# Recalibrated cost model of the list scheduler, earlier priority for weight and activation loads in the dense pipeline, and pair-matrix stores issued from the scalar engine's DMA queue

A Trainium2 kernel in Tile, reviewed for correctness before it was run.

## The reference

~~~python
import jax, jax.numpy as jnp
from jax import lax
import numpy as np
D_MODEL = 1024
BATCH = 1
SEQ = 1024
DEPTH = 2
GRID_W = 64
CTX_LEN = 256
HEAD_DIM = 64
BRANCH_W = D_MODEL // 4
MIX_W = 4 * BRANCH_W
H_A = BRANCH_W // HEAD_DIM
G_D = BRANCH_W // HEAD_DIM
QKV_CONV = 3
SHORT_CONV = 3
CONF_CONV = 31
GDN_CHUNK = 64
GDN_CHUNK_LOG2 = 6
MLP_CHUNK = 128
EPS = 1e-6
A_COLS = 3 * BRANCH_W + 4 * H_A
B_COLS = 3 * BRANCH_W
C_COLS = 2 * BRANCH_W
D_COLS = 2 * BRANCH_W
IN_COLS = A_COLS + B_COLS + C_COLS + D_COLS + MIX_W
kernel_name = 'hybrid_parallel_group_flow_block'
def rmsnorm(x, g):
    xf = x.astype(jnp.float32)
    y = xf * lax.rsqrt(jnp.mean(xf * xf, axis=-1, keepdims=True) + EPS)
    return (y * g.astype(jnp.float32)).astype(x.dtype)
def layernorm(x, g, b):
    xf = x.astype(jnp.float32)
    mu = jnp.mean(xf, axis=-1, keepdims=True)
    xc = xf - mu
    var = jnp.mean(xc * xc, axis=-1, keepdims=True)
    y = xc * lax.rsqrt(var + EPS) * g.astype(jnp.float32) + b.astype(jnp.float32)
    return y.astype(x.dtype)
def l2norm(x):
    return x * lax.rsqrt(jnp.sum(x * x, axis=-1, keepdims=True) + EPS)
def dwconv(x, w):
    k = w.shape[0]
    return lax.conv_general_dilated(
        x, w[:, None, :].astype(x.dtype), window_strides=(1,),
        padding=[(k // 2, k // 2)], dimension_numbers=('NWC', 'WIO', 'NWC'),
        feature_group_count=x.shape[-1])
def to_col_major(x):
    bsz, t, ch = x.shape
    rows = t // GRID_W
    return x.reshape(bsz, rows, GRID_W, ch).transpose(0, 2, 1, 3).reshape(bsz, t, ch)
def from_col_major(x):
    bsz, t, ch = x.shape
    rows = t // GRID_W
    return x.reshape(bsz, GRID_W, rows, ch).transpose(0, 2, 1, 3).reshape(bsz, t, ch)
def gdn_chunked(q, k, v, g, beta, s0):
    bsz, t, h, dk = q.shape
    n = t // GDN_CHUNK
    def chunks(a):
        a = a.reshape((bsz, n, GDN_CHUNK) + a.shape[2:])
        return jnp.moveaxis(a, 3, 2)
    qc, kc, vc, gc, bc = (chunks(a) for a in (q, k, v, g, beta))
    gcum = jnp.cumsum(gc, axis=-1)
    idx = jnp.arange(GDN_CHUNK)
    incl = idx[:, None] >= idx[None, :]
    strict = idx[:, None] > idx[None, :]
    decay = jnp.exp(jnp.where(incl, gcum[..., :, None] - gcum[..., None, :], -jnp.inf))
    kb = kc * bc[..., None]
    lmat = -jnp.where(strict, jnp.einsum('bnhid,bnhjd->bnhij', kb, kc) * decay, 0.0)
    tinv = jnp.eye(GDN_CHUNK, dtype=jnp.float32) + lmat
    power = lmat
    for _ in range(GDN_CHUNK_LOG2 - 1):
        power = power @ power
        tinv = tinv + tinv @ power
    u = tinv @ (vc * bc[..., None])
    w = tinv @ (kb * jnp.exp(gcum)[..., None])
    attn = jnp.einsum('bnhid,bnhjd->bnhij', qc, kc) * decay
    qg = qc * jnp.exp(gcum)[..., None]
    kdec = kc * jnp.exp(gcum[..., -1:] - gcum)[..., None]
    glast = jnp.exp(gcum[..., -1])
    def step(s, xs):
        qg_i, kdec_i, u_i, w_i, attn_i, gl_i = xs
        v_new = u_i - w_i @ s
        o_i = qg_i @ s + attn_i @ v_new
        s = s * gl_i[..., None, None] + jnp.einsum('bhcd,bhce->bhde', kdec_i, v_new)
        return s, o_i
    xs = tuple(jnp.moveaxis(a, 1, 0) for a in (qg, kdec, u, w, attn, glast))
    s_fin, o = lax.scan(step, s0, xs)
    o = o.transpose(1, 0, 3, 2, 4).reshape(bsz, t, h, -1)
    return o, s_fin
def gdn_bidir(pa, s0_f, s0_b, conv_w, a_log, dt_bias):
    bsz, t, _ = pa.shape
    qkv = jax.nn.silu(dwconv(pa[..., :3 * BRANCH_W], conv_w)).astype(jnp.float32)
    q, k, v = (a.reshape(bsz, t, H_A, HEAD_DIM) for a in jnp.split(qkv, 3, axis=-1))
    q = l2norm(q) * (HEAD_DIM ** -0.5)
    k = l2norm(k)
    ab = pa[..., 3 * BRANCH_W:A_COLS].astype(jnp.float32).reshape(bsz, t, 4, H_A)
    g = -jnp.exp(a_log.astype(jnp.float32)) * jax.nn.softplus(ab[:, :, :2] + dt_bias.astype(jnp.float32))
    beta = jax.nn.sigmoid(ab[:, :, 2:])
    o_f, s_f = gdn_chunked(q, k, v, g[:, :, 0], beta[:, :, 0], s0_f)
    rev = lambda a: jnp.flip(a, axis=1)
    o_b, s_b = gdn_chunked(rev(q), rev(k), rev(v), rev(g[:, :, 1]), rev(beta[:, :, 1]), s0_b)
    return (o_f + rev(o_b)).astype(pa.dtype), s_f, s_b
def spatial_gate(u, v, w_s, b_s):
    bsz, t, _ = v.shape
    n = t // MLP_CHUNK
    vv = v.reshape(bsz, n, MLP_CHUNK, G_D, HEAD_DIM)
    mixed = jnp.einsum('gpq,bnqgd->bnpgd', w_s, vv) + b_s.T[None, None, :, :, None]
    return u * mixed.reshape(bsz, t, BRANCH_W)
def mixer_output(o_a, p, gdn_norm_g, short_conv_w, conf_conv_w, conf_conv_b, conf_ln_g,
                 conf_ln_b, smlp_ln_g, smlp_ln_b, smlp_w, smlp_b, w_out):
    bsz, t, _ = p.shape
    y_a = rmsnorm(o_a, gdn_norm_g).reshape(bsz, t, BRANCH_W)
    off = A_COLS
    b_gate, c_gate, x_in = jnp.split(p[..., off:off + B_COLS], 3, axis=-1)
    y_b = b_gate * dwconv(c_gate * x_in, short_conv_w)
    off += B_COLS
    glu_a, glu_b = jnp.split(p[..., off:off + C_COLS], 2, axis=-1)
    z = dwconv(glu_a * jax.nn.sigmoid(glu_b), conf_conv_w) + conf_conv_b
    y_c = jax.nn.silu(layernorm(z, conf_ln_g, conf_ln_b))
    off += C_COLS
    u, v = jnp.split(p[..., off:off + D_COLS], 2, axis=-1)
    y_d = spatial_gate(u, layernorm(v, smlp_ln_g, smlp_ln_b), smlp_w, smlp_b)
    y = jnp.concatenate([y_a, y_b, y_c, y_d], axis=-1) * jax.nn.silu(p[..., IN_COLS - MIX_W:])
    return y @ w_out
def setup_inputs(seed: int = 0) -> dict:
    key = jax.random.key(seed)
    ks = jax.random.split(key, 24)
    nrm = lambda k, s, sc: jax.random.normal(k, s, jnp.float32) * sc
    dt = jnp.exp(jax.random.uniform(ks[9], (DEPTH, 2, H_A), jnp.float32, np.log(1e-3), np.log(1e-1)))
    return {
        'x': nrm(ks[0], (BATCH, SEQ, D_MODEL), 1.0),
        'c': nrm(ks[1], (BATCH, D_MODEL), 1.0),
        'ctx': nrm(ks[2], (BATCH, CTX_LEN, D_MODEL), 1.0),
        'c_ctx': nrm(ks[3], (D_MODEL,), 1.0),
        'norm_g': 1.0 + nrm(ks[4], (DEPTH, D_MODEL), 0.05),
        'w_ada': nrm(ks[5], (DEPTH, D_MODEL, 3 * D_MODEL), 0.5 * D_MODEL ** -0.5),
        'b_ada': nrm(ks[6], (DEPTH, 3 * D_MODEL), 0.02),
        'w_in': nrm(ks[7], (DEPTH, D_MODEL, IN_COLS), D_MODEL ** -0.5),
        'qkv_conv_w': nrm(ks[8], (DEPTH, QKV_CONV, 3 * BRANCH_W), QKV_CONV ** -0.5),
        'a_log': jnp.log(jax.random.uniform(ks[10], (DEPTH, 2, H_A), jnp.float32, 1.0, 16.0)),
        'dt_bias': dt + jnp.log(-jnp.expm1(-dt)),
        'gdn_norm_g': 1.0 + nrm(ks[11], (DEPTH, HEAD_DIM), 0.05),
        'short_conv_w': nrm(ks[12], (DEPTH, SHORT_CONV, BRANCH_W), SHORT_CONV ** -0.5),
        'conf_conv_w': nrm(ks[13], (DEPTH, CONF_CONV, BRANCH_W), CONF_CONV ** -0.5),
        'conf_conv_b': nrm(ks[14], (DEPTH, BRANCH_W), 0.02),
        'conf_ln_g': 1.0 + nrm(ks[15], (DEPTH, BRANCH_W), 0.05),
        'conf_ln_b': nrm(ks[16], (DEPTH, BRANCH_W), 0.02),
        'smlp_ln_g': 1.0 + nrm(ks[17], (DEPTH, BRANCH_W), 0.05),
        'smlp_ln_b': nrm(ks[18], (DEPTH, BRANCH_W), 0.02),
        'smlp_w': nrm(ks[19], (DEPTH, G_D, MLP_CHUNK, MLP_CHUNK), MLP_CHUNK ** -0.5),
        'smlp_b': 1.0 + nrm(ks[20], (DEPTH, G_D, MLP_CHUNK), 0.02),
        'w_out': nrm(ks[21], (DEPTH, MIX_W, D_MODEL), MIX_W ** -0.5),
        'final_g': 1.0 + nrm(ks[22], (D_MODEL,), 0.05),
    }
def reference(x, c, ctx, c_ctx, norm_g, w_ada, b_ada, w_in, qkv_conv_w, a_log, dt_bias,
              gdn_norm_g, short_conv_w, conf_conv_w, conf_conv_b, conf_ln_g, conf_ln_b,
              smlp_ln_g, smlp_ln_b, smlp_w, smlp_b, w_out, final_g):
    bsz = x.shape[0]
    xc = ctx
    silu_c = jax.nn.silu(c)
    silu_cc = jax.nn.silu(c_ctx)
    s_zero = jnp.zeros((bsz, H_A, HEAD_DIM, HEAD_DIM), jnp.float32)
    for l in range(DEPTH):
        last = l == DEPTH - 1
        mod = silu_c @ w_ada[l] + b_ada[l]
        shift, scale, gate = jnp.split(mod[:, None, :], 3, axis=-1)
        mod_c = silu_cc @ w_ada[l] + b_ada[l]
        shift_c, scale_c, gate_c = jnp.split(mod_c, 3, axis=-1)
        h = rmsnorm(x, norm_g[l]) * (1.0 + scale) + shift
        hc = rmsnorm(xc, norm_g[l]) * (1.0 + scale_c) + shift_c
        col_major = l % 2 == 1
        if col_major:
            h = to_col_major(h)
        p = h @ w_in[l]
        pc = hc @ (w_in[l][:, :A_COLS] if last else w_in[l])
        o_ctx, s_f, s_b = gdn_bidir(pc[..., :A_COLS], s_zero, s_zero, qkv_conv_w[l], a_log[l], dt_bias[l])
        o_lat, _, _ = gdn_bidir(p[..., :A_COLS], s_f, s_b, qkv_conv_w[l], a_log[l], dt_bias[l])
        y = mixer_output(o_lat, p, gdn_norm_g[l], short_conv_w[l], conf_conv_w[l], conf_conv_b[l],
                         conf_ln_g[l], conf_ln_b[l], smlp_ln_g[l], smlp_ln_b[l], smlp_w[l],
                         smlp_b[l], w_out[l])
        if col_major:
            y = from_col_major(y)
        x = x + gate * y
        if not last:
            yc = mixer_output(o_ctx, pc, gdn_norm_g[l], short_conv_w[l], conf_conv_w[l], conf_conv_b[l],
                              conf_ln_g[l], conf_ln_b[l], smlp_ln_g[l], smlp_ln_b[l], smlp_w[l],
                              smlp_b[l], w_out[l])
            xc = xc + gate_c * yc
    return rmsnorm(x, final_g)
_drawn_inputs = setup_inputs
def setup_inputs(seed=0):
    import zlib
    import numpy as np
    out = dict(_drawn_inputs(seed))
    spreads = {}
    factors = {'ctx': 5.823,
     'c_ctx': 8.0,
     'gdn_norm_g': 7.727,
     'conf_conv_b': 8.0,
     'conf_ln_g': 8.0,
     'conf_ln_b': 8.0,
     'smlp_ln_g': 7.716,
     'smlp_ln_b': 8.0,
     'smlp_b': 8.0}
    for name, (base, spread) in spreads.items():
        noise = np.random.default_rng([zlib.crc32(name.encode()), seed]).standard_normal(out[name].shape)
        drawn = base * np.exp(spread * noise) if base else spread * noise
        out[name] = __import__('jax').numpy.asarray(drawn.astype(out[name].dtype))
    for name, factor in factors.items():
        out[name] = (out[name] * factor).astype(out[name].dtype)
    return out
~~~

## The kernel before

This version passed the check below.

Parts that the change does not touch are left out, as marked.

~~~python
import heapq
import math
from contextlib import ExitStack
import concourse.bass as bass
import concourse.tile as tile
from concourse import mybir
from concourse._compat import with_exitstack
F32 = mybir.dt.float32
F32R = mybir.dt.float32r
AF = mybir.ActivationFunctionType
ALU = mybir.AluOpType
PSUM = bass.MemoryType.PSUM
DRAM = bass.MemoryType.DRAM
P = 128
D = 1024
KC = D // P
SEQ = 1024
CTX = 256
DEPTH = 2
GRID_W = 64
GRID_H = SEQ // GRID_W
IN_COLS = 3600
NH = 4
HD = 64
CH = 32
EPS = 1e-6
COL_Q, COL_K, COL_V, COL_AB = 0, 256, 512, 768
COL_BG, COL_CG, COL_XI = 784, 1040, 1296
COL_GA, COL_GB = 1552, 1808
COL_U, COL_VD = 2064, 2320
COL_GATE = 2576
UB = 2176
PV_NG, PV_BA, PV_QKV, PV_SC, PV_CF, PV_CB, PV_LG, PV_LB, PV_GN = 0, 8, 24, 42, 48, 110, 112, 114, 116
PV_N = 117
TWO = {"ss", "rs", "rt", "bs", "v1"}
TC, G = 64, 4
CAPS = {"u": 11, "b": 6, "g": 2, "w": 2, "r": 2}
AHEAD_SCAN, AHEAD_GDN, AHEAD_INV, AHEAD_CONV, AHEAD_H, AHEAD_SPLIT = 800, 300, 0, 600, 0, 600
LOAD, ONLY, TAU = 2.5, 3, 6
WIN, DENSE, TDENSE = 4096 / 1200, 0.4, 4
STEP = (1.2, 1.4, 1.5)
FIRST = 6
UNITS = 1
ORDER1 = "cAcTAccAAtaagaaagsasddddbbbbbbbb"
ORDER = "CCAAAAAACCGGDDDDSSBBcBcBBcBBcBtaaaaasagsgddddbbbbbbbb"
PIECES = ((0, 512), (512, 256), (768, 256))
class Op:
    __slots__ = ("area", "alts", "eng", "fn", "cost", "prio", "deps", "users", "tiles", "ready", "ready_from", "need", "finish", "start",
                 "dma", "mode")
class Engine:
    def __init__(self, prog, name, real):
        self.prog, self.name, self.real = prog, name, real
    def __getattr__(self, method):
        f = getattr(self.real, method)
        return lambda *a, **k: self.prog.record(self.name, method, f, a, k)
class Program:
    LAT = {("PE", "PE"): 0.0, ("PE", "ACT"): 0.2, ("PE", "DVE"): 0.2, ("PE", "POOL"): 0.2, ("DVE", "DVE"): 0.13,
# ... lines 58 to 60 left out
    TABLE = {"Silu": "S", "Exp": "E", "Ln": "L", "Sqrt": "R"}
    def __init__(self, nc):
        self.nc = nc
        self.ops, self.slots, self.hist, self.tileops, self.bufs = [], {}, {}, {}, {}
        self.masks, self.boost, self.joined = {}, 0, None
        self.quads = False
        self.tensor, self.vector = Engine(self, "PE", nc.tensor), Engine(self, "DVE", nc.vector)
        self.scalar, self.gpsimd = Engine(self, "ACT", nc.scalar), Engine(self, "POOL", nc.gpsimd)
        self.sync = Engine(self, "SP", nc.sync)
    def own(self, tile, key, bufs):
        self.slots[tile.name] = key
        self.bufs[key] = bufs
        return tile
    def region(self, a):
# ... lines 75 to 81 left out
        if r is None:
            off += sum(st * (n - 1) for st, n in pat if st < 0)
            p0, f0 = divmod(off, fs)
            p1, m = p0, 1
            for st, n in sorted((abs(st), n) for st, n in pat):
                if st >= fs:
                    p1 += st // fs * (n - 1)
                elif st == 1:
                    m = (1 << n) - 1
                elif st:
                    acc = 0
                    for i in range(n):
                        acc |= m << (st * i)
                    m = acc
            r = self.masks[key] = (p0, p1 + 1, m << f0)
        return r
    @staticmethod
    def cols(a):
        n = 1
        for s in a.shape[1:]:
            n *= s
        return n
    def estimate(self, eng, method, out, ins, args, kw):
        acc = kw.get("accum_out") is not None
        n = max(self.cols(out), max([self.cols(x) for x in ins[:1]] or [0]))
        ps = any(str(x.space) == "MemoryType.PSUM" or bass.MemoryType.PSUM in str(x.space) for x in ins)
        ptr = sum(1 for x in ins if self.cols(x) == 1) if n > 1 else 0
        if eng == "PE":
            if method == "transpose":
                return 0.12
            lhsT, rhs = ins[0], ins[1]
            n, m, k = self.cols(rhs), self.cols(lhsT), lhsT.shape[0]
            if "r" in str(rhs.dtype).split("float32")[-1]:
                return max(0.107, n / 2400.0 + 0.0133)
            if m <= 64 or k <= 64:
                return max(0.116, 0.01 + n * 4 / 2400.0) / (4 if self.quads else self.side_by_side(k, m))
            return max(0.214, n * 4 / 2400.0) if n > 16 else 0.4
        if eng == "ACT":
            return (0.051 if ps else 0.093) + n / 1200.0 + 0.093 * (ptr + acc)
        if eng == "DVE":
            if method == "reciprocal":
                return 0.07 + n * 0.00625
            if method in ("tensor_scalar", "tensor_copy") and not ps:
                return 0.069 + n / 1920.0 + 0.06 * ptr
            return 0.069 + n / 960.0 + 0.06 * ptr
        if method == "memset":
            return 0.036 + n * 0.00083
        return 0.15 + n * 0.0021
    @staticmethod
    def side_by_side(k, m):
        return max(P // (32 if k <= 32 else 64 if k <= 64 else P), P // (32 if m <= 32 else 64 if m <= 64 else P))
    def either(self, *calls):
        alts = []
        for e, method, args, kw in calls:
            alts.append((getattr(self, e), method, args, kw))
        self.add([(g.name, m, getattr(g.real, m), a, k) for g, m, a, k in alts])
    def join(self):
        return len(self.ops) - 1
    def record(self, eng, method, f, args, kw):
        self.add([(eng, method, f, args, kw)])
    def add(self, calls):
        isap = lambda x: hasattr(x, "ap") and hasattr(x, "offset")
        eng, method, f, args, kw = calls[0]
        aps = lambda args, kw: ([args[0]] + ([kw["accum_out"]] if kw.get("accum_out") is not None else []),
                                [x for x in args[1:] if isap(x)] +
                                [v for k, v in kw.items() if k != "accum_out" and isap(v)])
        outs, ins = aps(args, kw)
        op = Op()
        i = len(self.ops)
        op.prio, op.users, op.ready, op.need, op.finish = i + self.boost, [], 0.0, 0, None
        op.alts, op.dma, op.area, op.mode = {}, 0.0, 0.0, None
        if eng == "PE":
            side = lambda x: 32 if x <= 32 else 64 if x <= 64 else P
            op.mode, op.area = (P, P), 1.0
            if method != "transpose":
                k, m = side(ins[0].shape[0]), side(self.cols(ins[0]))
                op.mode, op.area = (k, m), k * m / (P * P) * self.side_by_side(k, m)
        if eng == "SP":
            n = args[0].size() if callable(args[0].size) else args[0].size
            run = min(x.ap[-1][1] if x.ap[-1][0] == 1 else 1 for x in (args[0], args[1]))
            op.dma = n * 4 / 360e3 * (1.0 if run >= 128 else 2.0)
        for e, m, fn, ar, k in calls:
            table = None
            if e == "ACT" and m == "activation":
                func = ar[2] if len(ar) > 2 else k.get("func")
                table = self.TABLE.get(str(func).split(".")[-1])
            o, n = aps(ar, k)
            cost = 0.475 if e == "SP" else self.estimate(e, m, o[0], n, ar, k)
            op.alts[e] = ((lambda fn=fn, ar=ar, k=k: fn(*ar, **k)), cost, table)
        deps, tiles = set(), set()
        for w, aps in ((False, ins), (True, outs)):
            for a in aps:
                name = a.name
                if bass.MemoryType.PSUM in str(a.space):
                    m = self.region(a)[2]
                    lo, hi = ((m & -m).bit_length() - 1) // 512, (m.bit_length() - 1) // 512
                    reg = (0, 128, (2 << hi) - (1 << lo))
                elif name in self.slots or bass.MemoryType.DRAM in str(a.space):
                    if name not in self.slots and not name.startswith(self.DRAM_OWN):
                        continue
                    reg = self.region(a)
                else:
                    continue
                if name in self.slots:
                    tiles.add(name)
                h = self.hist.setdefault(name, [])
                keep = []
                for e in h:
                    j, jw, (p0, p1, m) = e
                    if j == i:
                        keep.append(e)
                        continue
                    hit = p0 < reg[1] and reg[0] < p1 and (m & reg[2])
                    if hit and (w or jw):
                        deps.add(j)
                        if w and reg[0] <= p0 and p1 <= reg[1] and not (m & ~reg[2]):
                            continue
                    keep.append(e)
                keep.append((i, w, reg))
                self.hist[name] = keep
        if self.joined is not None and eng == "PE":
            deps.add(self.joined)
            self.joined = None
        op.deps, op.tiles = deps, sorted(tiles)
        for t in tiles:
            self.tileops.setdefault(t, []).append(i)
        self.ops.append(op)
    DRAM_OWN = ("x1", "xs", "ylat", "yctx", "gd", "zd", "zb", "at", "grow")
    def schedule(self):
# ... lines 211 to 213 left out
        for t, l in sorted(self.tileops.items(), key=lambda kv: kv[1][0]):
            k = self.slots[t]
            queues.setdefault(k, []).append(t)
            left[t] = len(l)
        for q in queues.values():
            q.reverse()
        for i, op in enumerate(ops):
            op.need = len(op.deps) + len(op.tiles)
            op.start = None
            for j in op.deps:
                ops[j].users.append(i)
        engs = ("PE", "ACT", "DVE", "POOL", "SP")
        free = {e: 0.0 for e in engs}
        busy = dict(free)
# ... lines 228 to 231 left out
        def enable(i):
            op = ops[i]
            if op.need == 0:
                for e in op.alts:
                    r = 0.0
                    for j, lat in op.ready_from:
                        r = max(r, lat[e] if isinstance(lat, dict) else lat)
                    heapq.heappush(future[e], (max(op.ready, r), op.prio, i))
# ... lines 240 to 248 left out
        for op in ops:
            op.ready_from = []
        for i, op in enumerate(ops):
            enable(i)
# ... lines 253 to 256 left out
        while len(order) < len(ops):
# ... lines 258 to 287 left out
            op = ops[i]
            fn, cost, tb = op.alts[e]
            if len(op.alts) > 1:
                def finish(x):
                    idle = max(0.0, t - free[x])
                    ahead = any(ops[k].start is None and (q < op.prio or len(ops[k].alts) == 1) for q, k in avail[x])
                    u = busy[x] * math.exp(-idle / TAU)
                    return max(free[x], t) + op.alts[x][1] * (1 + ONLY * ahead + LOAD * u * u)
                other = min(finish(x) for x in op.alts if x != e)
                if other < finish(e) - 0.05:
                    heapq.heappush(fu, (t + 0.2, op.prio, i))
                    if not av:
                        free[e] = max(free[e], t + 0.01)
                    continue
            if tb and tb != table:
                cost += 1.28
                table = tb
            if e == "PE":
                if op.mode != mode:
                    cost += 0.1
                mode = op.mode
                if not warm:
                    cost *= 2
                a, b = t, t + cost
                recent = recent * math.exp((lastpe - b) / TDENSE) + op.area * (1 - math.exp(-cost / TDENSE))
                lastpe = b
                while True:
                    edge = (win + 1) * WIN
                    if b < edge:
                        act += (b - max(a, win * WIN)) * op.area
                        break
                    if a < edge:
                        act += (edge - max(a, win * WIN)) * op.area
                    warm = act > (0.35 if warm else 0.645) * WIN
                    act, win = 0.0, win + 1
            op.start, op.eng, op.fn, op.cost = t, e, fn, cost
            busy[e] = 1 - (1 - busy[e] * math.exp((free[e] - t) / TAU)) * math.exp(-cost / TAU)
            free[e] = t + cost
            if e == "SP":
                dma_free = max(dma_free, t + 1.1) + op.dma
                op.finish = dma_free + 0.95
            else:
                op.finish = t + cost
            order.append(i)
            for u in op.users:
                o = ops[u]
                o.ready_from.append((i, op.finish if e == "SP" else
                                     {x: op.finish + (0.12 if x == "SP" else self.LAT[e, x]) for x in o.alts}))
                o.need -= 1
                enable(u)
            for tl in op.tiles:
                left[tl] -= 1
                if left[tl] == 0:
                    k = self.slots[tl]
                    heapq.heappush(freed[k], max(ops[j].finish for j in self.tileops[tl]) + 0.1)
                    grant(k)
        self.span = max(op.finish for op in ops)
        for i in order:
            ops[i].fn()
class Weave:
    def __init__(self):
        self.t, self.k = 0.0, 0
        self.threads, self.due, self.flags = [], [], set()
    def spawn(self, prio, gen, delay=0.0):
        self.k += 1
        self.threads.append([prio, self.k, gen, self.t + delay, None])
        self.threads.sort(key=lambda a: a[:2])
    def later(self, dt, fn):
        self.k += 1
        heapq.heappush(self.due, (self.t + dt, self.k, fn))
    def flush_one(self):
        heapq.heappop(self.due)[2]()
    def flag(self, name):
# ... lines 361 to 393 left out
class Block:
    def __init__(self, es, tc, ins, out, dbg=None):
        self.tc, self.nc, self.i, self.out = tc, Program(tc.nc), ins, out
        pool = lambda name, bufs, **kw: es.enter_context(tc.tile_pool(name=name, bufs=bufs, **kw))
        self.cp = pool("cp", 1)
# ... lines 399 to 414 left out
    def take(self, kind, shape, dt=F32):
# ... lines 416 to 419 left out
        return self.nc.own(self.pools[kind].tile(shape, dt, tag=kind, name=self.nm(kind)), kind, CAPS[kind])
# ... lines 421 to 428 left out
    def small(self, tag, shape):
        bufs = 2 if tag in TWO else 1
        return self.nc.own(self.sp.tile(shape, F32, tag=tag, name=self.nm(tag), bufs=bufs), "s" + tag, bufs)
    def const(self, tag, shape, dt=F32):
        return self.nc.own(self.cp.tile(shape, dt, tag=tag, name=self.nm(tag)), "c" + tag, 1)
    def psm(self, shape):
        return self.nc.own(self.mmp.tile(shape, F32, tag="mm", name=self.nm("mm")), "mm", 3)
    def psx(self, shape):
# ... lines 437 to 439 left out
        if t is None:
            self.xi = (self.xi + 1) % 3
            if self.scanning or self.xi == 2:
                return self.nc.own(self.ax.tile(shape, F32, tag="ax", name=self.nm("ax")), "ax", 1)
# ... lines 444 to 454 left out
    def scan_pair(self, k):
        return self.nc.own(self.sc.tile([P, 2, 512], F32, tag=f"sc{k}", name=self.nm("sc")), f"sc{k}", 1)
# ... lines 457 to 469 left out
    def boosted(self, b, gen):
        while True:
            old, self.nc.boost = self.nc.boost, self.nc.boost - b
            try:
                v = next(gen)
            except StopIteration:
                return
            finally:
                self.nc.boost = old
            yield v
    def tr(self, out, src, ident):
# ... lines 481 to 642 left out
    def ada_rest(self):
        nc = self.nc
        for l in range(2):
            self.grow[l] = self.dp.tile([2, 3 * D], F32, name=self.nm("grow"))
# ... lines 647 to 709 left out
            self.copy(hh[o], hf)
            self.two(hl[o], hf, hh[o].bitcast(F32), ALU.subtract)
    def split(self, hi, lo, raw):
        self.nc.scalar.copy(hi, raw)
        self.two(lo, raw, hi.bitcast(F32), ALU.subtract)
    def dense(self, items):
        n = len(items)
        raws, ws = {}, {}
        st = {"l": 0, "s": 0}
        def pump(i):
            while True:
                s, moved = st["s"], False
                if s < min(i + 4, n) and s in raws:
                    it = items[s]
                    if self.room(it.pool)():
                        w = self.take(it.pool, [P, 2] + it.shape, F32R)
                        self.nc.boost -= AHEAD_SPLIT
                        self.split(w[:, 0], w[:, 1], raws.pop(s))
                        self.nc.boost += AHEAD_SPLIT
                        self.free("r")
                        ws[s] = w
                        st["s"] += 1
                        moved = True
                q = st["l"]
                if q < min(i + 6, n) and self.room("r")() and (items[q].cond is None or items[q].cond()):
                    raws[q] = r = self.take("r", [P] + items[q].shape)
                    items[q].load(r)
                    st["l"] += 1
                    moved = True
                if not moved:
                    return
        for i, it in enumerate(items):
            pump(i)
            while i not in ws:
                yield lambda: (st["l"] > i or items[i].cond is None or items[i].cond()) and \
                    (i not in raws or self.room(it.pool)())
                pump(i)
            for k, v in enumerate(it.run(ws[i])):
                if k % 8 == 0:
                    pump(i)
                yield v
            del ws[i]
            self.free(it.pool)
    def mm3(self, ps, aw, ax, K=KC, ks=None, st=None):
        ks = ks or range(K)
        for i, k in enumerate(ks):
            while st and st.hk <= k:
                yield lambda: st.hk > k
            self.mm(ps, aw[0](k), ax[0](k), start=(i == 0), stop=False)
            yield
            self.mm(ps, aw[0](k), ax[1](k), start=False, stop=False)
            yield
            self.mm(ps, aw[1](k), ax[0](k), start=False, stop=(i == K - 1))
            if i < K - 1:
                yield
    def proj(self, st, c0, evac, done=None, pre=None, blocks=None):
        def load(r):
            self.nc.sync.dma_start(r, self.i["w_in"][st.l, :, c0:c0 + P].rearrange("(k p) f -> p k f", p=P))
        def run(w):
            if not st.ready:
# ... lines 770 to 785 left out
    def token_major(self, st, with_vd):
# ... lines 787 to 794 left out
        def run0(w):
            keep.append(w)
            self.cnt["u"] += 1
            return
            yield
        def run1(w):
            keep.append(w)
            if not st.ready:
                yield st.hflag
# ... lines 804 to 847 left out
    def group_c(self, st):
# ... lines 849 to 866 left out
        for j in range(2):
            out.append(self.proj(st, COL_GB + j * P, ev_b(j), pre=pre))
            out.append(self.proj(st, COL_GA + j * P, ev_a(j), done=done(j)))
        return out
    def group_c_conv(self, st, j):
# ... lines 872 to 960 left out
    def group_b(self, st):
# ... lines 962 to 977 left out
        def conv(j):
            def go():
                self.conv3(st.acc[j], st.cx[j], T, lambda t: self.pv[l][:, PV_SC + 2 * t + j:PV_SC + 2 * t + j + 1])
                if j == 1 and not st.ctx:
                    self.free("u")
            return go
        def ev_g(j):
            def go(ps, b0, n):
                g = self.gblk([P, n])
                nc.scalar.activation(g, ps, AF.Silu)
                s = st.acc[j][:, b0:b0 + n]
                self.two(s, s, g, ALU.mult)
                self.free("g")
            return go
        def ev_o(j, ps, b0, n):
            s = st.acc[j][:, b0:b0 + n]
            nc.vector.tensor_tensor(s, s, ps, ALU.mult)
            self.store(st.y[(2 + j) * P:(3 + j) * P, b0:b0 + n], s, 0.9)
        out = []
        for j in range(2):
            out.append(self.proj(st, COL_CG + j * P, ev_c(j), pre=pre))
            out.append(self.proj(st, COL_XI + j * P, ev_x(j), done=conv(j)))
        for j in range(2):
            out.append(self.proj(st, COL_GATE + (2 + j) * P, ev_g(j)))
        keep = []
        def load(j):
            return lambda r: nc.sync.dma_start(r, self.i["w_in"][l, :, COL_BG + j * P:COL_BG + (j + 1) * P]
                                               .rearrange("(k p) f -> p k f", p=P))
        def run0(w):
            keep.append(w)
            self.cnt["w"] += 1
            return
            yield
        def run1(w):
            keep.append(w)
            for bi, (b0, n) in enumerate(st.blocks):
                for j in range(2):
# ... lines 1015 to 1080 left out
    def group_a_gates(self, st):
        nc = self.nc
        st.gd = self.dp.tile([2 * P, st.T], F32, name=self.nm("gd"))
# ... lines 1084 to 1099 left out
    def group_a(self, st, need_q):
# ... lines 1101 to 1108 left out
        def item(kind, hh):
# ... lines 1110 to 1112 left out
            def done():
                dst = st.v[:, hh] if kind == 2 else st.qk[hh][:, kind]
                base = PV_QKV + kind * 2 + hh
                self.nc.boost -= AHEAD_CONV
                self.conv3(dst, pad(), T, lambda t: self.pv[l][:, base + 6 * t:base + 6 * t + 1])
                nc.scalar.activation(dst, dst, AF.Silu)
                if kind:
                    nc.vector.transpose(st.pad[:, hh, 1:T + 1], dst)
                if kind == 1:
                    self.shuffle(st.kst, st.pad, hh, st.n)
                self.nc.boost += AHEAD_CONV
                if hh == 1:
                    self.W.flag(st.f("qkv"[kind]))
            return self.proj(st, kind * 256 + hh * P, ev, done=done, pre=pre)
        return [item(kind, hh) for kind in ((1, 0, 2) if need_q else (1, 2)) for hh in range(2)]
    def gdn(self, st, need_q, states):
# ... lines 1129 to 1131 left out
        S = lambda tag, shape: self.small(tag, shape)
        V = lambda tag, k: self.small(f"{tag}{st.ctx:d}", [P, k, m])
# ... lines 1134 to 1196 left out
        if need_q:
            yield st.f("q")
            yield conv
            st.at = self.dp.tile([2, P, n, P], F32, name=self.nm("at"))
        yield self.room("u")
        st.X = self.u([P, max(1, n // 8), CH * CH])
        for c0, gi, s0, last in ((0, 0, 0, 0), (2, 0, 2, 0), (12, 0, 4, 0), (14, 0, 6, 1), (4, 1, 0, 0), (6, 1, 2, 0), (8, 1, 4, 0),
                                 (10, 1, 6, 1)) if n == 16 else ((0, 0, 0, 0), (2, 0, 2, 1)):
            yield from self.pair_matrices(st, c0, gi, s0, need_q)
            if last:
                self.W.spawn(1 if gi == 0 else 2, self.boosted(AHEAD_INV, self.invert(st, gi)))
# ... lines 1208 to 1216 left out
        yield 5.0
        for c0 in range(0, m, 8):
            v = st.nkv.rearrange("p c (h e) -> p (c h) e", h=2)[:, c0:c0 + 8]
            self.two(v, v, st.nk[:, c0:c0 + 8].unsqueeze(2).to_broadcast([P, 8, HD]), ALU.mult)
        if need_q:
            yield from self.norms(st, 0, nq)
# ... lines 1223 to 1261 left out
    def pair_matrices(self, st, c0, gi, s0, need_q):
        nc, n = self.nc, st.n
        if s0 == 0:
            st.zd[gi] = self.dp.tile([3, 2 * min(n, 8), P, TC], F32, name=self.nm("zd"))
        zd = st.zd[gi]
        cs, sh = slice(2 * c0, 2 * c0 + 4), [P, 2, 4, TC]
        yield self.room("b", 4)
        gx, rw, dm = self.blk(sh), self.blk(sh), self.blk(sh)
        bc = lambda a: a[:, :, cs].unsqueeze(3).to_broadcast(sh)
        rx = self.RX.unsqueeze(2).to_broadcast(sh)
        self.two(gx, bc(st.g), rx, ALU.mult)
        self.two(rw, bc(st.wn), rx, ALU.mult)
        yield 0.9
        pe = self.psx(sh)
        for d in range(2):
            self.mm(pe[:, d], self.Lm[d], gx[:, d])
        nc.scalar.activation(dm, pe, AF.Exp)
        self.two(dm, dm, rw, ALU.mult)
        pk = self.psx([P, 2, 4, TC])
        for c in range(2):
            t0 = (c0 + c) * TC
            for hh in range(2):
                for p in range(2):
                    s = slice(p * TC, (p + 1) * TC)
                    q = st.qk[hh]
                    kT = q[s, 1, t0:t0 + TC]
                    if need_q:
                        self.mm(pk[s, :, 2 * c + hh, :], kT, q[s, :, t0:t0 + TC])
                    else:
                        self.mm(pk[s, 1, 2 * c + hh, :], kT, kT)
        both = lambda k: pk[:, k:k + 1].to_broadcast(sh)
        nc.vector.tensor_tensor(gx, both(1), dm, ALU.mult)
        if need_q:
            nc.vector.tensor_tensor(rw, both(0), dm, ALU.mult)
            for d in range(2):
                nc.sync.dma_start(st.at[d, :, c0:c0 + 2], rw[:, d].rearrange("p (c h) i -> p c (h i)", h=2))
        z = self.blk([P, 4, TC])
        nc.vector.transpose(z.rearrange("p a i -> p (a i)"), gx[:, 1].rearrange("p a i -> p (a i)"))
        for d, t in ((0, gx[:, 0]), (1, gx[:, 1]), (2, z)):
            to = zd[d, 2 * s0:2 * s0 + 4].rearrange("(c h) p i -> h p c i", h=2)
            t = t.rearrange("p (c h) i -> p h c i", h=2)
            nc.sync.dma_start(to[0], t[:, 0])
            for p in range(2):
                nc.sync.dma_start(to[1, (1 - p) * TC:(2 - p) * TC], t[p * TC:(p + 1) * TC, 1])
        self.free("b", 4)
        yield 1.5
    def invert(self, st, gi):
        nc, n = self.nc, st.n
        zd, ns = st.zd[gi], 2 * min(n, 8)
        nb = 8 * ns
        zb = st.zb[gi] = self.dp.tile([nb, CH * CH], F32, name=self.nm("zb"))
        X = st.X[0:nb, gi, :]
        yield 2.5
        for d in range(2):
            for b in range(2):
                src = zd[2 * d].rearrange("s (p b j) i -> (s p) b j i", p=2, b=2)[:, b, :, b * CH:(b + 1) * CH]
                o = d * nb // 2 + b
                nc.sync.dma_start(X[o:o + nb // 2 - 1:2].rearrange("p (j i) -> p j i", i=CH), src)
        X3 = X.rearrange("p (j i) -> p j i", i=CH)
        yield 6.0
        yield self.room("b")
        tb = self.blk([P, 512])
        for p in range(CH - 2, 0, -1):
            w = CH - 1 - p
            tmp = tb[0:nb, 0:p * w].rearrange("p (r c) -> p r c", c=w)
            nc.vector.tensor_tensor(tmp, X3[:, 0:p, p:p + 1].to_broadcast([nb, p, w]),
                                    X3[:, p:p + 1, p + 1:CH].to_broadcast([nb, p, w]), ALU.mult)
            nc.vector.tensor_tensor(X3[:, 0:p, p + 1:CH], X3[:, 0:p, p + 1:CH], tmp, ALU.add)
            yield 0.2 + p * w * 0.0022
        self.free("b")
# ... lines 1332 to 1337 left out
    def scan(self, st, S, need_o):
# ... lines 1339 to 1354 left out
        def prep(j):
            T, AT = Ts[j % 2], ATs[j % 2]
# ... lines 1357 to 1360 left out
            C, CT, LG = self.blk([P, 2, 2 * G, CH]), self.blk([P, 2, 2 * G, CH]), self.blk([P, 2, 2 * G, CH])
            LO, H = LG[:, 0], LG[:, 1]
            for d in range(2):
# ... lines 1364 to 1373 left out
                if need_o:
                    nc.sync.dma_start(AT[:, d].rearrange("p (c h) i -> p c (h i)", h=2), st.at[d, :, cs[d]:cs[d] + G])
            yield 3.0
            nc.vector.transpose(CT.rearrange("p d s i -> p (d s i)"), C.rearrange("p d s i -> p (d s i)"))
# ... lines 1378 to 1402 left out
        def out(bank, s, i, v1, at):
            AT = ATs[s // G % 2]
            quads((bank[half[p ^ hh], 1, d, hh, :], AT[half[p], d, 2 * (G - 1 - i if d else i) + hh], v1[half[p], d, hh, :])
                  for d, hh, p in each)
        def out_add(bank, s, i, v1, at):
            oc = st.o[:, two_of(s, n - 1 - s)].rearrange("p d (h e) -> p d h e", h=2)
            fresh = s < n // 2
            ot = oc if fresh else self.small("ot", sh)
            if at is None:
                nc.vector.tensor_scalar(ot, bank[:, 1], -1.0, None, ALU.mult)
            else:
                nc.vector.tensor_tensor(ot, at, bank[:, 1], ALU.subtract)
            if not fresh:
                self.two(oc, oc, ot, ALU.add)
# ... lines 1417 to 1419 left out
        for s in range(n):
# ... lines 1421 to 1427 left out
            A = pair(0, 2)
# ... lines 1429 to 1442 left out
            if pend:
                out(Bk, *pend)
                out_add(Bk, *pend)
            at = None
            if need_o and not first:
                at = self.small("at", sh)
                nc.vector.tensor_tensor(at, Bk[:, 0], sg(1), ALU.mult)
            gs = None
            if not (first or last):
# ... lines 1452 to 1461 left out
            if need_o:
                v1 = self.small("v1", sh)
                nc.scalar.copy(v1, A[:, 1])
                pend = (s, i, v1, at)
            yield STEP[1]
            if not last:
# ... lines 1468 to 1486 left out
    def gdn_out(self, st):
# ... lines 1488 to 1492 left out
        nc.vector.tensor_scalar(rq, st.rq, HD ** -0.5, None, ALU.mult)
        for c0 in range(0, m, 8):
            yield self.room("b")
            sq = self.blk([P, 8, HD])
            nc.scalar.activation(sq, o[:, c0:c0 + 8], AF.Square)
            nc.vector.tensor_reduce(ss[:, c0:c0 + 8], sq, mybir.AxisListType.X, ALU.add)
            self.free("b")
            yield 0.7
# ... lines 1501 to 1544 left out
    def out_item(self, st, tt, x, gate, hstage, pieces=((0, 512), (512, 512))):
# ... lines 1546 to 1548 left out
        F = self.W.flags
        def load(r):
            nc.sync.dma_start(r, st.y[:, tt * P:(tt + 1) * P].rearrange("(k p) t -> p k t", p=P))
        def run(yt):
            yield f"wo{st.l}"
            for c0, n in pieces:
                cs = slice(c0, c0 + n)
                ps = self.psm([P, n])
                yield from self.mm3(ps, (lambda k: yt[:, 0, k, :], lambda k: yt[:, 1, k, :]),
# ... lines 1558 to 1569 left out
class Stream:
# ... lines 1571 to 1589 left out
    def tiles_a(self):
        B, T = self.B, self.T
# ... lines 1592 to 1604 left out
    def tiles_c(self):
        B, T = self.B, self.T
# ... lines 1607 to 1612 left out
    def tiles_b(self):
        B, T = self.B, self.T
        if self.ctx:
            self.cx = [self.ctx_cb(j)[:, 2 * T + 30:3 * T + 32] for j in range(2)]
            self.acc = [self.ctx_cb(j)[:, 3 * T + 32:4 * T + 32] for j in range(2)]
        else:
            c, a = B.u([P, 2, T + 2]), B.u([P, 2, T])
            self.cx, self.acc = [c[:, 0], c[:, 1]], [a[:, 0], a[:, 1]]
    def tile_vd(self):
        if self.ctx:
# ... lines 1623 to 1629 left out
def hybrid_kernel(es: ExitStack, tc: tile.TileContext, ins, out, dbg=None):
    B = Block(es, tc, ins, out)
    nc, W = B.nc, B.W
    x0 = ins["x"].rearrange("a t d -> (a t) d")
    c0 = ins["ctx"].rearrange("a t d -> (a t) d")
    of = out.rearrange("a t d -> (a t) d")
    x1 = B.dp.tile([SEQ, D], F32, name="x1")
    ylat = [B.dp.tile([D, SEQ], F32, name=f"ylat{l}") for l in range(DEPTH)]
    yctx = B.dp.tile([D, CTX], F32, name="yctx")
# ... lines 1639 to 1645 left out
    def new_h(st):
        if st.ctx:
            st.hh, st.hl = B.u([P, KC, CTX], F32R), B.u([P, KC, CTX], F32R)
        else:
            st.hh = nc.own(B.hp.tile([P, KC, SEQ], F32R, tag="hh", name=f"hh{st.l}"), "hh", 1)
            st.hl = nc.own(B.hp.tile([P, KC, SEQ], F32R, tag="hl", name=f"hl{st.l}"), "hl", 1)
# ... lines 1652 to 1656 left out
    def dense0():
# ... lines 1658 to 1662 left out
        for k in ORDER:
            if k in "XY":
                p, q = ("C", "c") if k == "X" else ("G", "g")
                items.append(both(it[p].pop(0), it[q].pop(0)))
            elif k == "t":
                items += it[k]
            else:
                items.append(it[k].pop(0))
        return items
    def prologue():
        B.setup()
        order = (0, 4, 1, 5, 2, 6, 3, 7)
        big = [nc.own(B.hp.tile([P, KC, SEQ], F32, tag=t, name="w" + t), t, 1) for t in ("hh", "hl")]
# ... lines 1676 to 1680 left out
        for tt in range(2):
            nc.sync.dma_start(xt[:, tt], c0[tt * P:(tt + 1) * P])
        vec = B.layer_vectors(0)
        next(vec)
# ... lines 1685 to 1756 left out
    def load_x(tt):
        src = x0[tt * P:(tt + 1) * P] if tt < 8 else c0[(tt - 8) * P:(tt - 7) * P]
        xbuf[tt] = B.xb[:, tt % 2]
        nc.sync.dma_start(xbuf[tt], src)
# ... lines 1761 to 1788 left out
    def out_items():
# ... lines 1790 to 1810 left out
        for k in ORDER1:
            if k in "Tt":
                items += it[k]
            else:
                items.append(it[k].pop(0))
        items += [B.out_item(st1, tt, lambda tt=tt: lambda: xbuf.get(tt + 20), lambda: B.gate1, final(tt),
                             PIECES if tt == 7 else ((0, 512), (512, 512))) for tt in range(8)]
        return items
    ov = of.rearrange("(r w) d -> w r d", w=GRID_W)
    def x_loader1():
        yield st1.f("in")
        big = nc.own(B.hp.tile([P, KC, D], F32, tag="hh", name="xfin"), "hh", 1)
        aux = nc.own(B.hp.tile([P, KC, D], F32, tag="hl", name="aux"), "hl", 1)
        B.gate1, B.fg = aux[:, 0], aux[:, 1]
        B.xn = [aux[:, 2 + i] for i in range(4)]
        nc.sync.dma_start(B.gate1, B.grow[1][0, 2 * D:3 * D].partition_broadcast(P))
        nc.sync.dma_start(B.fg, ins["final_g"].partition_broadcast(P))
        for tt in range(8):
            xbuf[20 + tt] = big[:, tt]
            nc.sync.dma_start(big[:, tt], x1[tt * P:(tt + 1) * P])
    def final(tt):
        def go():
# ... lines 1833 to 1843 left out
            ss = B.small("s3", [P, 4])
            for i, (c0, n) in enumerate(PIECES):
                yield B.room("b")
                j = B.blk([P, n])
                nc.scalar.activation(j, x[:, c0:c0 + n], AF.Square, accum_out=ss[:, i:i + 1])
                B.free("b")
                B.two(xn[:, c0:c0 + n], x[:, c0:c0 + n], B.fg[:, c0:c0 + n], ALU.mult)
            s, r, t = ss[:, 3:4], B.small("rs", [P, 1]), B.small("rt", [P, 1])
            nc.vector.tensor_reduce(s, ss[:, 0:3], mybir.AxisListType.X, ALU.add)
            nc.vector.tensor_scalar(s, s, 1.0 / D, EPS, ALU.mult, ALU.add)
            B.rsqrt(r, s, t)
            for c0 in (0, 512):
                B.affine(xn[:, c0:c0 + 512], xn[:, c0:c0 + 512], r)
                nc.sync.dma_start(ov[tt * w:(tt + 1) * w, :, c0:c0 + 512], xn[:, c0:c0 + 512])
        return go
    W.spawn(1, prologue())
# ... lines 1860 to 1867 left out
_INS = ["x", "c", "ctx", "c_ctx", "norm_g", "w_ada", "b_ada", "w_in", "qkv_conv_w", "a_log", "dt_bias", "gdn_norm_g",
        "short_conv_w", "conf_conv_w", "conf_conv_b", "conf_ln_g", "conf_ln_b", "smlp_ln_g", "smlp_ln_b", "smlp_w",
        "smlp_b", "w_out", "final_g"]
_OUT = ((1, SEQ, D), "float32")
def kernel(**inputs):
# ... lines 1873 to 1877 left out
    for name in _INS:
        a = _np.ascontiguousarray(inputs[name])
        arrays[f"in_{name}"] = a
        aps[name] = nc.dram_tensor(f"in_{name}", a.shape, mybir.dt.from_np(a.dtype), kind="ExternalInput").ap()
    o = nc.dram_tensor("out_0", _OUT[0], mybir.dt.from_np(_np.dtype(_OUT[1])), kind="ExternalOutput").ap()
# ... lines 1883 to 1887 left out
~~~

## The change

The kernel records its whole instruction stream, orders it with its own list scheduler and then issues it to Tile. The change brings the per-instruction estimates for PE, ACT, DVE and DMA issue closer to measured times. It gives the raw-tile loads in `dense` the same priority lead as the splits that consume them. It also moves the DRAM stores of `pair_matrices` from the sync queue to the scalar queue, so they do not hold up the weight loads, and teaches the scheduler that any `dma_start` has DMA completion timing.

~~~diff
--- before.py
+++ after.py
@@ -107,21 +107,25 @@
         ps = any(str(x.space) == "MemoryType.PSUM" or bass.MemoryType.PSUM in str(x.space) for x in ins)
         ptr = sum(1 for x in ins if self.cols(x) == 1) if n > 1 else 0
         if eng == "PE":
             if method == "transpose":
-                return 0.12
+                return 0.11 if ins[0].shape[0] > 64 else 0.03
             lhsT, rhs = ins[0], ins[1]
             n, m, k = self.cols(rhs), self.cols(lhsT), lhsT.shape[0]
             if "r" in str(rhs.dtype).split("float32")[-1]:
                 return max(0.107, n / 2400.0 + 0.0133)
             if m <= 64 or k <= 64:
                 return max(0.116, 0.01 + n * 4 / 2400.0) / (4 if self.quads else self.side_by_side(k, m))
             return max(0.214, n * 4 / 2400.0) if n > 16 else 0.4
         if eng == "ACT":
-            return (0.051 if ps else 0.093) + n / 1200.0 + 0.093 * (ptr + acc)
+            return (0.155 if ps else 0.19) + n / 1200.0 + 0.05 * ptr + 0.093 * acc
         if eng == "DVE":
+            if n == 1:
+                return 0.155
             if method == "reciprocal":
                 return 0.07 + n * 0.00625
+            if method == "tensor_tensor" and not ps and 128 < n <= 256:
+                return 0.4
             if method in ("tensor_scalar", "tensor_copy") and not ps:
                 return 0.069 + n / 1920.0 + 0.06 * ptr
             return 0.069 + n / 960.0 + 0.06 * ptr
         if method == "memset":
@@ -155,9 +159,9 @@
             op.mode, op.area = (P, P), 1.0
             if method != "transpose":
                 k, m = side(ins[0].shape[0]), side(self.cols(ins[0]))
                 op.mode, op.area = (k, m), k * m / (P * P) * self.side_by_side(k, m)
-        if eng == "SP":
+        if method == "dma_start":
             n = args[0].size() if callable(args[0].size) else args[0].size
             run = min(x.ap[-1][1] if x.ap[-1][0] == 1 else 1 for x in (args[0], args[1]))
             op.dma = n * 4 / 360e3 * (1.0 if run >= 128 else 2.0)
         for e, m, fn, ar, k in calls:
@@ -165,9 +169,9 @@
             if e == "ACT" and m == "activation":
                 func = ar[2] if len(ar) > 2 else k.get("func")
                 table = self.TABLE.get(str(func).split(".")[-1])
             o, n = aps(ar, k)
-            cost = 0.475 if e == "SP" else self.estimate(e, m, o[0], n, ar, k)
+            cost = 0.62 if method == "dma_start" else self.estimate(e, m, o[0], n, ar, k)
             op.alts[e] = ((lambda fn=fn, ar=ar, k=k: fn(*ar, **k)), cost, table)
         deps, tiles = set(), set()
         for w, aps in ((False, ins), (True, outs)):
             for a in aps:
@@ -322,17 +326,17 @@
                     act, win = 0.0, win + 1
             op.start, op.eng, op.fn, op.cost = t, e, fn, cost
             busy[e] = 1 - (1 - busy[e] * math.exp((free[e] - t) / TAU)) * math.exp(-cost / TAU)
             free[e] = t + cost
-            if e == "SP":
+            if op.dma:
                 dma_free = max(dma_free, t + 1.1) + op.dma
                 op.finish = dma_free + 0.95
             else:
                 op.finish = t + cost
             order.append(i)
             for u in op.users:
                 o = ops[u]
-                o.ready_from.append((i, op.finish if e == "SP" else
+                o.ready_from.append((i, op.finish if op.dma else
                                      {x: op.finish + (0.12 if x == "SP" else self.LAT[e, x]) for x in o.alts}))
                 o.need -= 1
                 enable(u)
             for tl in op.tiles:
@@ -732,9 +736,11 @@
                         moved = True
                 q = st["l"]
                 if q < min(i + 6, n) and self.room("r")() and (items[q].cond is None or items[q].cond()):
                     raws[q] = r = self.take("r", [P] + items[q].shape)
+                    self.nc.boost -= AHEAD_SPLIT
                     items[q].load(r)
+                    self.nc.boost += AHEAD_SPLIT
                     st["l"] += 1
                     moved = True
                 if not moved:
                     return
@@ -1293,17 +1299,17 @@
         nc.vector.tensor_tensor(gx, both(1), dm, ALU.mult)
         if need_q:
             nc.vector.tensor_tensor(rw, both(0), dm, ALU.mult)
             for d in range(2):
-                nc.sync.dma_start(st.at[d, :, c0:c0 + 2], rw[:, d].rearrange("p (c h) i -> p c (h i)", h=2))
+                nc.scalar.dma_start(st.at[d, :, c0:c0 + 2], rw[:, d].rearrange("p (c h) i -> p c (h i)", h=2))
         z = self.blk([P, 4, TC])
         nc.vector.transpose(z.rearrange("p a i -> p (a i)"), gx[:, 1].rearrange("p a i -> p (a i)"))
         for d, t in ((0, gx[:, 0]), (1, gx[:, 1]), (2, z)):
             to = zd[d, 2 * s0:2 * s0 + 4].rearrange("(c h) p i -> h p c i", h=2)
             t = t.rearrange("p (c h) i -> p h c i", h=2)
-            nc.sync.dma_start(to[0], t[:, 0])
+            nc.scalar.dma_start(to[0], t[:, 0])
             for p in range(2):
-                nc.sync.dma_start(to[1, (1 - p) * TC:(2 - p) * TC], t[p * TC:(p + 1) * TC, 1])
+                nc.scalar.dma_start(to[1, (1 - p) * TC:(2 - p) * TC], t[p * TC:(p + 1) * TC, 1])
         self.free("b", 4)
         yield 1.5
     def invert(self, st, gi):
         nc, n = self.nc, st.n
~~~

## The check

The check is the build for the chip, then a run in the instruction-level simulator with its race detector on. The run must end, and the outputs must be finite and agree with the reference within bounds. The ways it can end:

A. it passes
B. a data race: two accesses to the same memory (SBUF, PSUM or DRAM) that nothing orders, a PSUM bank conflict among them
C. a semaphore race: a wait that different increments can meet, or an increment or clear that is not ordered with a wait and can change what the wait sees
D. deadlock or hang: instructions wait on each other for ever, whether the build finds the cycle, the simulator stops, or the run times out
E. NaN or inf turns up in an output or on the way
F. wrong values: finite, but they differ from the reference by more than the check allows
G. a read of memory that was never written or still holds another tile's data, or an access out of bounds
H. the build refuses the kernel: no space, an operand or instruction that the hardware rules do not allow, or a check of the builder such as low-precision accumulation
I. the chip stops the program with an error

## The review, before the run

The arithmetic instructions, shapes and buffers are the same. What changes is the issue order, the engine picked for `either` ops, and the issuing queue of the stores in `pair_matrices`.

**1. Slot deadlock from a new order (least trusted place).** `op.prio = i + self.boost` now puts loads 600 positions earlier, and several estimates move.
- The visible set-up lists the tiles of each tag in recorded order: `sorted(self.tileops.items(), key=lambda kv: kv[1][0])`. An op is enabled only at `op.need == 0`, which counts dependencies plus tiles, so priority cannot skip either.
- With FIFO grants, a tile becomes grantable once enough earlier tiles of its tag are complete. That condition is monotone, so whether the schedule can finish does not depend on times or priorities.
- The `Weave` yields shown read no estimate or priority, so the recorded order should be unchanged. Its main loop is not shown.
- On the Tile side, a slot is handed on only after `left[tl] == 0`, when the old tile's last op is already in `order`. In issue order no tag then has more live tiles than `bufs`: `r` keeps 2, `b` keeps 6, `mm` keeps 3. Tile writes tiles of one tag first in that same order, so it can always advance.

**2. DMA on ACT inside the scheduler.**
- `if method == "dma_start"` sets `op.dma` for the scalar queue too. Cost is 0.62, and `table` stays None because `m == "activation"` is false.
- In `schedule`, `if op.dma:` replaces the SP test in both places. Every DMA moves at least one element, so `op.dma > 0`, and `self.LAT[e, x]` is never looked up with `e == "SP"`.
- Users receive a float, which `enable` accepts through `isinstance(lat, dict)`.
- The moved calls pass both operands positionally, so `args[0]`, `args[1]` and `aps` work.

**3. Stores from ACT: RAW and WAR in SBUF.** `rw` and `gx` are last written by explicit `nc.vector.tensor_tensor`, and `z` by `nc.vector.transpose`. The scalar sequencer therefore waits on a DVE semaphore that Tile emits. These are four `b` tiles (`gx`, `rw`, `dm`, `z`). `self.free("b", 4)` only counts at record time; the real reuse waits for the DMA, because Tile's release depends on every accessor.

**4. Cross-queue ordering in DRAM.** `st.at` and `zd` are now written from ACT and read from SP (`nc.sync.dma_start(X[o:...], src)` in `invert`, the `AT` load in `prep`). Both are `self.dp.tile` tiles, so Tile tracks them. Sharing the SP queue never ordered two DMAs where the second reads what the first writes: the Trainium skill's page on DMA bandwidth and descriptors says a dependent DMA needs the first one's completion semaphore. The old version already relied on such waits. Their names begin with "at" and "zd", both in `DRAM_OWN`, so the issue order also keeps writes before reads.

**5. Semaphores.** Tile gives HWDGE DMAs their completion ticks, and SP and ACT are both ordinary HWDGE issuers. No hand-written count exists. Two queues instead of one leave a small residual risk.

**6. Boosted loads.** `boost` is lowered and restored around `items[q].load(r)` with no yield in between, so `boosted` nests correctly. `w_in` is read-only. Loads of `st.y` touch `ylat` or `yctx`, which carry recorded dependencies on their stores, so they cannot pass them.

**7. PSUM.** `add` widens every PSUM access to whole banks, so two writes to one bank keep recorded order whatever the estimates say. Accumulation groups in `mm3` cannot become interleaved within a bank. In `pair_matrices`, `pe` is 2·4·64 = 512 fp32, one bank, written by two matmuls that do not accumulate on each other.

**8. Estimates.** The PE transpose reads `ins[0].shape[0]`, the source operand, which is present. The new DVE branches return plain numbers. A different engine choice through `either` computes the same function, and in `split` `lo` is formed from the `hi` actually written.

**9. Legality and space.** The access patterns are unchanged, plain and without a cast, which a DMA from ACT may carry. No tile was added or enlarged.

Chances: A 0.91, B 0.015, C 0.015, D 0.025, E 0.003, F 0.012, G 0.008, H 0.01, I 0.002.

Forecast: A

## The result

The version passed the check. It also gave the right result on a Trainium2 chip.

## Which parts matter

Each of these was run through the same check:

- the change without its part at lines 120 to 159 (from `return (0.051 if ps else 0.093) + n / 1200.0 + 0.093 * (ptr + acc)`) of the kernel before: passed the check
- the change without its part at lines 169 to 169 (from `cost = 0.475 if e == "SP" else self.estimate(e, m, o[0], n, ar, k)`) of the kernel before: passed the check
- the change without its part at lines 1297 to 1305 (from `nc.sync.dma_start(st.at[d, :, c0:c0 + 2], rw[:, d].rearrange("p (c h) `) of the kernel before: passed the check

## Why

The change alters when instructions are issued, which engine some of them take, and which queue starts the pair-matrix stores. It does not alter operands, shapes or formulas. Correctness therefore rests on the recorded dependencies, the slot rule and Tile's semaphores. None of these reads an estimate as a guarantee.

**Estimates and priorities.** An op enters a ready queue only under `if op.need == 0`, and `op.need = len(op.deps) + len(op.tiles)`. In the code shown, the new numbers and the 600-position lead choose among ops that are already allowed, and the numbers also choose the engine of an `either` op. The first left-out run agrees with this. It restores the old ACT and DVE estimates and also `if eng == "SP":`. The scalar-queue stores then keep `op.dma` at 0.0, and `if op.dma:` times them like short compute ops. The model finish time is too early, yet that version passed. The second run gives those stores an ACT compute estimate instead of 0.62, and it passed too.

**Stores on the scalar queue.** The sources `rw`, `gx` and `z` are last written by the Vector engine. The stores are recorded like any other op, so they are issued after those writes, and Tile puts the wait on the scalar side. `self.free("b", 4)` runs while the stream is recorded, before `schedule` issues anything; its body is left out. In the scheduler, a slot is handed on after `left[tl] == 0`, and the store is one of the ops counted in `left`. In Tile, the release of a tile depends on all its accessors.

**DRAM written from one queue and read from another.** `invert` reads `zd`, and `prep` reads `st.at`, both through `nc.sync.dma_start`. The Trainium skill's page on DMA bandwidth and descriptors says that a shared queue does not order a read behind an earlier DMA's write; the completion semaphore does. Leaving SP therefore removed no ordering of these reads behind the stores. The third left-out run keeps the stores on SP, and it also passed, so both placements pass the check.

**A slip that could have broken it.** For a DRAM tensor that is not in `self.slots`, dependencies are recorded only if its name passes `name.startswith(self.DRAM_OWN)`. Had the stores gone to a DRAM tile under another prefix, `continue` would have dropped the edge. The list scheduler could then issue the load before the store. Tile would take that order as the program's order, and the load would read memory that the store had not yet written. This was not run.

**Boosted loads.** `boost` is lowered and restored around `items[q].load(r)` with no `yield` between. A missing restore would shift later priorities; by the rule above that would affect the order chosen, not the dependencies. This was not run.

**What the evidence does not settle.** The transpose estimate, the boosted load and the `if op.dma:` pair were not removed on their own. The slot-granting code and the main loop of `Weave` are among the parts left out, so the runs show freedom from deadlock only for the estimates that were run; for any other set it rests on the visible rule and on grants that are not shown. No run shows whether the kernel became faster.

## On a chip

A simulator pass with the race detector leaves open how DMAs from the sync and scalar queues interleave in real time; the Trainium skill's DMA page says they share the same 16 engines and that the ordering a kernel author has between dependent ones is the completion semaphore. Here the chip run gave the right result, which agrees with those waits being in place.

## The review in hindsight

The forecast was right. Two steps decided it. The first is that "An op is enabled only at `op.need == 0`", so "priority cannot skip either"; the run with a wrong finish time for the scalar stores bears this out. The second is that "Sharing the SP queue never ordered two DMAs" where the second reads what the first writes, which disposes of the fear that the move lost an ordering of the DRAM reads behind the stores.

One step was looser than its wording. Under PSUM the review says that "two writes to one bank keep recorded order whatever the estimates say". The widening in `add` works on `self.hist`, which is keyed by tile name, so it covers writes inside one tile. Two different tiles that use a bank one after the other are kept apart by the slot count, which the review argued separately under slot deadlock, and by Tile's release, which it cites under the stores from ACT. The conclusion holds, but the line cited does not carry all of it.

The slot argument was rightly called the least trusted place, since it assumes first-in-first-out grants from the visible set-up.

## What to carry to other kernels

When a change touches only the cost model of a scheduler, find the test that makes an instruction eligible and check that no estimate enters it; here a version with wrong DMA finish times still passed. When a DMA moves to another issuing queue, check that the consumer waits on the completion semaphore, because sharing a queue never ordered a read behind an earlier DMA's write. Check too that the memory involved is covered by the dependency tracking, since a name filter can drop an edge silently.
